# A change to a kernel

A Trainium2 kernel in Tile. Each change is traced through the code before it is run; then its result is given, and at the end why.

## The inputs

From the reference program:

~~~python
D_MODEL = 2048
BATCH = 1
SEQ = 256
DEPTH = 1
N_META = 16
GDN_HEADS = 16
GDN_DK = 128
GDN_DV = 128
CONV_K = 4
CHUNK = 64
FOX_HEADS = 16
FOX_DH = 128
Q_BLOCK = 128
D_FF = 4 * D_MODEL
NORM_EPS = 1e-6
GDN_QK = GDN_HEADS * GDN_DK
GDN_V = GDN_HEADS * GDN_DV
GDN_CONV_DIM = 2 * GDN_QK + GDN_V
FOX_W = FOX_HEADS * FOX_DH
IN_SPLITS = (GDN_CONV_DIM, GDN_V, GDN_HEADS, GDN_HEADS, 3 * FOX_W, FOX_HEADS, D_MODEL, D_MODEL)
N_IN = sum(IN_SPLITS)
IN_SPLIT_IDX = tuple(int(i) for i in np.cumsum(IN_SPLITS)[:-1])
kernel_name = "gdn_fox_gated_hybrid_block"
_drawn_inputs = setup_inputs
def setup_inputs(seed: int = 0) -> dict:
    key = jax.random.key(seed)
    ks = jax.random.split(key, 20)
    f32 = jnp.float32
    nrm = lambda k, shape, scale: jax.random.normal(k, shape, f32) * scale
    gain = lambda k, shape: 1.0 + 0.02 * jax.random.normal(k, shape, f32)
    x = nrm(ks[0], (BATCH, SEQ, D_MODEL), 1.0)
    meta_tokens = nrm(ks[1], (N_META, D_MODEL), 1.0)
    mix_norm_g = gain(ks[2], (DEPTH, D_MODEL))
    w_in = nrm(ks[3], (DEPTH, D_MODEL, N_IN), D_MODEL ** -0.5)
    conv_w = nrm(ks[4], (DEPTH, CONV_K, GDN_CONV_DIM), CONV_K ** -0.5)
    a_log = jnp.log(jax.random.uniform(ks[5], (DEPTH, GDN_HEADS), f32, 1.0, 16.0))
    dt = jnp.exp(jax.random.uniform(ks[6], (DEPTH, GDN_HEADS), f32, math.log(1e-3), math.log(1e-1)))
    dt_bias = dt + jnp.log(-jnp.expm1(-dt))
    gdn_norm_g = gain(ks[7], (DEPTH, GDN_DV))
    w_o_gdn = nrm(ks[8], (DEPTH, GDN_V, D_MODEL), GDN_V ** -0.5)
    fox_q_norm_g = gain(ks[9], (DEPTH, FOX_DH))
    fox_k_norm_g = gain(ks[10], (DEPTH, FOX_DH))
    fox_f_bias = jax.random.uniform(ks[11], (DEPTH, FOX_HEADS), f32, 3.0, 6.0)
    w_o_fox = nrm(ks[12], (DEPTH, FOX_W, D_MODEL), FOX_W ** -0.5)
    w_out = nrm(ks[13], (DEPTH, D_MODEL, D_MODEL), D_MODEL ** -0.5)
    mlp_norm_g = gain(ks[14], (DEPTH, D_MODEL))
    w_up = nrm(ks[15], (DEPTH, D_MODEL, D_FF), D_MODEL ** -0.5)
    w_down = nrm(ks[16], (DEPTH, D_FF, D_MODEL), D_FF ** -0.5)
    final_norm_g = gain(ks[17], (D_MODEL,))
    return {"x": x, "meta_tokens": meta_tokens, "mix_norm_g": mix_norm_g, "w_in": w_in,
            "conv_w": conv_w, "a_log": a_log, "dt_bias": dt_bias, "gdn_norm_g": gdn_norm_g,
            "w_o_gdn": w_o_gdn, "fox_q_norm_g": fox_q_norm_g, "fox_k_norm_g": fox_k_norm_g,
            "fox_f_bias": fox_f_bias, "w_o_fox": w_o_fox, "w_out": w_out, "mlp_norm_g": mlp_norm_g,
            "w_up": w_up, "w_down": w_down, "final_norm_g": final_norm_g}
def setup_inputs(seed=0):
    import zlib
    import numpy as np
    out = dict(_drawn_inputs(seed))
    spreads = {}
    factors = {'mix_norm_g': 4.657,
     'gdn_norm_g': 8.0,
     'fox_q_norm_g': 8.0,
     'fox_k_norm_g': 8.0,
     'mlp_norm_g': 12.695,
     'final_norm_g': 7.906}
    for name, (base, spread) in spreads.items():
        noise = np.random.default_rng([zlib.crc32(name.encode()), seed]).standard_normal(out[name].shape)
        drawn = base * np.exp(spread * noise) if base else spread * noise
        out[name] = __import__('jax').numpy.asarray(drawn.astype(out[name].dtype))
    for name, factor in factors.items():
        out[name] = (out[name] * factor).astype(out[name].dtype)
    return out
~~~

## The kernel

This version passes the check below. Parts that the changes do not touch are left out, as marked.

~~~python
from contextlib import ExitStack
import concourse.bass as bass
import concourse.tile as tile
from concourse import mybir
from concourse.masks import make_identity
from concourse._compat import with_exitstack
F32 = mybir.dt.float32
F32R = mybir.dt.float32r
BF16 = mybir.dt.bfloat16
AF = mybir.ActivationFunctionType
ALU = mybir.AluOpType
AX = mybir.AxisListType
P = 128
D = 2048
KT = D // P
NM = 16
T = NM + 256
H = 16
DFF = 4 * D
EPS = 1e-6
NEG = -1e30
TMP_BUFS = {"t128": 18, "t272": 10, "t512": 4}
C_Q, C_K, C_V, C_Z = 0, 2048, 4096, 6144
C_B, C_FQ, C_FK, C_FV, C_F = 8192, 8224, 10272, 12320, 14368
C_GA, C_GB = 14384, 16432
@with_exitstack
def hybrid_block(ctx: ExitStack, tc: tile.TileContext, x, meta_tokens, mix_norm_g, w_in, conv_w, a_log,
# ... lines 28 to 31 left out
    xf = x.rearrange("b s d -> (b s) d")
    outf = out.rearrange("b s d -> (b s) d")
    win = w_in.rearrange("l k n -> (l k) n")
# ... lines 35 to 38 left out
    wdn = w_down.rearrange("l k n -> (l k) n")
    const = ctx.enter_context(tc.tile_pool(name="const", bufs=1))
    big = ctx.enter_context(tc.tile_pool(name="big", bufs=7))
    tmp = ctx.enter_context(tc.tile_pool(name="tmp", bufs=1, reuse_waits="tile"))
    wraw = ctx.enter_context(tc.tile_pool(name="wraw", bufs=3))
    wspl = ctx.enter_context(tc.tile_pool(name="wspl", bufs=3))
    dram = ctx.enter_context(tc.tile_pool(name="dram", bufs=1, space=bass.MemoryType.DRAM))
    psA = ctx.enter_context(tc.tile_pool(name="psA", bufs=4, space=bass.MemoryType.PSUM))
    psS = ctx.enter_context(tc.tile_pool(name="psS", bufs=4, space=bass.MemoryType.PSUM))
    def tt(shape, name, dtype=F32):
        n = 1
        for d in shape[1:]:
            n *= d
        for size, tag in ((128, "t128"), (272, "t272"), (512, "t512")):
            if n <= size:
                return tmp.tile(shape, dtype, name=name, tag=tag, bufs=TMP_BUFS[tag])
        raise ValueError(n)
    def big_tile(shape, name, dtype=F32):
        return big.tile(shape, dtype, name=name, tag="big")
    def ps_tile():
        return psS.tile([P, 512], F32, name="ps", tag="ps")
    def acc_tile():
        return psA.tile([P, 512], F32, name="acc", tag="acc")
    act, dve, pe, pool = nc.scalar, nc.vector, nc.tensor, nc.gpsimd
    def acopy(out, in_, scale=1.0):
        act.activation(out=out, in_=in_, func=AF.Copy, scale=scale)
    def f(ap):
        return ap.bitcast(F32)
    tasks = []
    done = set()
    def pump():
        for g in list(tasks):
            try:
                next(g)
            except StopIteration:
                tasks.remove(g)
    def drain():
        while tasks:
            pump()
    def until(*names):
        while not all(n in done for n in names):
            yield
    def pause(n):
        for _ in range(n):
            yield
    def split(raw, nk, ncol):
        wh = wspl.tile([P, nk, ncol], F32R, name="wh", tag="wh")
        wl = wspl.tile([P, nk, ncol], F32R, name="wl", tag="wl")
        with tc.high_priority():
            acopy(wh, raw)
            dve.tensor_tensor(out=wl, in0=raw, in1=f(wh), op=ALU.subtract)
        return wh, wl
    def stream(w, c0, ncol, nkt, k0=0):
        per = 2048 // ncol
        wv = w.rearrange("(kt p) n -> p kt n", p=P)
        for a in range(0, nkt, per):
            raw = wraw.tile([P, per, ncol], F32, name="raw", tag="raw")
            nc.sync.dma_start(out=raw, in_=wv[:, k0 + a:k0 + a + per, c0:c0 + ncol])
            half = per // 2
            for b in range(2):
                wh, wl = split(raw[:, b * half:(b + 1) * half, :], half, ncol)
                for i in range(half):
                    yield a + b * half + i, wh[:, i, :], wl[:, i, :]
    def gemm_ws(w, c0, uh_, ul_, n0, n1):
        n = n1 - n0
        accs = [acc_tile(), acc_tile()]
        for kt, wh, wl in stream(w, c0, 256, KT):
            for c in range(2):
                s = slice(c * P, (c + 1) * P)
                o = accs[c][:, 0:n]
                pe.matmul(o, wh[:, s], uh_[:, kt, n0:n1], start=(kt == 0), stop=False)
                pe.matmul(o, wh[:, s], ul_[:, kt, n0:n1], start=False, stop=False)
                pe.matmul(o, wl[:, s], uh_[:, kt, n0:n1], start=False, stop=(kt == KT - 1))
            pump()
        return accs
    def gemm_ts(w, c0, lh, ll, nkt, k0=0):
        accs = [acc_tile(), acc_tile()]
        for kt, wh, wl in stream(w, c0, 512, nkt, k0):
            for t in range(2):
                a, b = lh(kt, t), ll(kt, t)
                pe.matmul(accs[t], a, wh, start=(kt == 0), stop=False)
                pe.matmul(accs[t], a, wl, start=False, stop=False)
                pe.matmul(accs[t], b, wh, start=False, stop=(kt == nkt - 1))
            pump()
        return accs
    X = big_tile([P, 2, D], "X")
    Xm = big_tile([NM, D], "Xm")
    nc.sync.dma_start(out=Xm, in_=meta_tokens)
    for t in range(2):
        for i in range(2):
            s = slice(i * 1024, (i + 1) * 1024)
            nc.sync.dma_start(out=X[:, t, s], in_=xf[t * P:(t + 1) * P, s])
    pa = tt([35, P], "pa")
    act.dma_start(out=pa[0:16], in_=mix_norm_g.rearrange("l (a p) -> (l a) p", p=P))
    act.dma_start(out=pa[16:32], in_=mlp_norm_g.rearrange("l (a p) -> (l a) p", p=P))
    act.dma_start(out=pa[32:33], in_=gdn_norm_g)
    act.dma_start(out=pa[33:34], in_=fox_q_norm_g)
    act.dma_start(out=pa[34:35], in_=fox_k_norm_g)
    bc = const.tile([P, 3, H], F32, name="bc")
    act.dma_start(out=bc[:, 0, :], in_=a_log.partition_broadcast(P))
    act.dma_start(out=bc[:, 1, :], in_=dt_bias.partition_broadcast(P))
    act.dma_start(out=bc[:, 2, :], in_=fox_f_bias.partition_broadcast(P))
    rawS = wraw.tile([P, KT, 48], F32, name="rawS", tag="raw")
    wv = win.rearrange("(kt p) n -> p kt n", p=P)
    act.dma_start(out=rawS[:, :, 0:32], in_=wv[:, :, C_B:C_B + 32])
    act.dma_start(out=rawS[:, :, 32:48], in_=wv[:, :, C_F:C_F + 16])
    pb = [tt([96, P], f"pb{i}") for i in range(2)]
    cwv = conv_w.rearrange("l t (c p) -> (l t c) p", p=P)
    for i in range(2):
        act.dma_start(out=pb[i], in_=cwv[i * 96:(i + 1) * 96, :])
    rs = const.tile([P, 3], F32, name="rs")
    dve.memset(rs, 1.0)
    ident = const.tile([P, P], F32, name="ident")
    make_identity(nc, ident)
    nh = const.tile([P, 48], F32, name="nh")
    dve.memset(nh, -0.5)
    ph = const.tile([P, 48], F32, name="ph")
    dve.memset(ph, 0.5)
    ones = const.tile([P, P], F32, name="ones")
    dve.memset(ones, 1.0)
    identb = const.tile([P, P], BF16, name="identb")
    dve.tensor_copy(out=identb, in_=ident)
    ut = const.tile([P, P], F32, name="ut")
    pool.affine_select(out=ut, in_=ones, compare_op=ALU.is_ge, fill=0.0, base=0,
                       pattern=[[1, P]], channel_multiplier=-1)
    mask_up = const.tile([P, P], F32, name="mask_up")
    dve.tensor_scalar(out=mask_up, in0=ut, scalar1=-1.0, scalar2=-NEG, op0=ALU.add, op1=ALU.mult)
    maskb = const.tile([P, P], BF16, name="maskb")
    pool.memset(maskb, 0.0)
    pool.affine_select(out=maskb, in_=maskb, compare_op=ALU.is_ge, fill=NEG, base=0,
                       pattern=[[-1, P]], channel_multiplier=1)
    def powc(out, in_, e):
        pool.tensor_tensor(out=out, in0=in_, in1=e, op=ALU.pow)
    pT = const.tile([P, 35], F32, name="pT")
    ps = ps_tile()
    pe.transpose(out=ps[:, 0:35], in_=pa, identity=ident[:35, :35])
    dve.tensor_copy(out=pT, in_=ps[:, 0:35])
    gqk = const.tile([P, 1], F32, name="gqk")
    dve.tensor_tensor(out=gqk, in0=pT[:, 33:34], in1=pT[:, 34:35], op=ALU.mult)
    rp = const.tile([P, 2, 2], F32, name="rp")
    U = big_tile([P, 2, D], "U")
    Um = big_tile([NM, D], "Um")
    act.activation(out=Um, in_=Xm, func=AF.Square, accum_out=rs[:NM, 0:1])
    for t in range(2):
        act.activation(out=U[:, t, 0:1024], in_=X[:, t, 0:1024], func=AF.Square, accum_out=rp[:, t, 0:1])
        dve.scalar_tensor_tensor(out=U[:, t, 1024:D], in0=X[:, t, 1024:D], scalar=1.0, in1=X[:, t, 1024:D],
                                 op0=ALU.mult, op1=ALU.mult, accum_out=rp[:, t, 1:2])
    dve.tensor_tensor(out=rs[:, 1:3], in0=rp[:, :, 0], in1=rp[:, :, 1], op=ALU.add)
    dve.tensor_scalar(out=rs, in0=rs, scalar1=1.0 / D, scalar2=EPS, op0=ALU.mult, op1=ALU.add)
    powc(rs, rs, nh[:, 0:3])
    for i in range(2):
        s = slice(i * 1024, (i + 1) * 1024)
        acopy(Um[:, s], Xm[:, s], scale=rs[:NM, 0:1])
        acopy(U[:, 1, s], X[:, 1, s], scale=rs[:, 2:3])
        dve.tensor_scalar(out=U[:, 0, s], in0=X[:, 0, s], scalar1=rs[:, 1:2], scalar2=None, op0=ALU.mult)
    uh = big_tile([P, KT, T], "uh", F32R)
    ul = big_tile([P, KT, T], "ul", F32R)
    for kt in range(KT):
        s = slice(kt * P, (kt + 1) * P)
        ps = ps_tile() if kt % 2 else acc_tile()
# ... lines 199 to 205 left out
    cwT = const.tile([P, 4, 48], F32, name="cwT")
    ps = ps_tile()
# ... lines 208 to 211 left out
    sm = const
    wh, wl = split(rawS, KT, 48)
    acc = acc_tile()
    for kt in range(KT):
# ... lines 216 to 219 left out
    gt = sm.tile([P, 3, 48], F32, name="gt")
    beta = sm.tile([P, 3, H], F32, name="beta")
    vv = sm.tile([P, 3, 32], F32, name="vv")
    ea = sm.tile([P, H], F32, name="ea")
    e1 = sm.tile([P, 3, 32], F32, name="e1")
    e2 = sm.tile([P, 3, 32], F32, name="e2")
    e3 = sm.tile([P, 3, 32], F32, name="e3")
    gl = sm.tile([P, 3, 32], F32, name="gl")
    G = sm.tile([P, 3, 32], F32, name="G")
    Gl = sm.tile([P, 2, H], F32, name="Gl")
    eGl = sm.tile([P, 2, H], F32, name="eGl")
    kds = sm.tile([P, 2, H], F32, name="kds")
    eG = sm.tile([P, 2, H], F32, name="eG")
    neG = sm.tile([P, 2, H], F32, name="neG")
    DTm = const.tile([NM, H, NM], F32, name="DTm")
    DT = big_tile([P, 2, H, P], "DT")
    def decay(dst, gcol, n):
        np_, nh_ = dst.partition_size(), dst.shape[1]
        dve.tensor_tensor(out=dst, in0=dst, in1=gcol.rearrange("p (h o) -> p h o", o=1).broadcast_to([np_, nh_, n]),
                          op=ALU.subtract)
        dve.tensor_tensor(out=dst, in0=dst,
                          in1=mask_up[:np_, 0:n].rearrange("p (o i) -> p o i", o=1).broadcast_to([np_, nh_, n]),
                          op=ALU.add)
        act.activation(out=dst, in_=dst, func=AF.Exp)
    dG = dram.tile([32, T], F32, name="dG")
    def gates(acc):
        gs = tt([48, T], "cv")
        acopy(gs, acc[:48, 0:T])
        yield
        ps = ps_tile()
# ... lines 250 to 299 left out
        ps = ps_tile()
# ... lines 301 to 317 left out
    tasks.append(gates(acc))
    def conv_silu(dst, acc, ct, n, lead):
        w = [cwT[:, k, ct:ct + 1] for k in range(4)]
        cv = tt([P, T], "cv")
        m = n - lead
        with tc.high_priority():
            conv_taps(cv, acc, w, n, m, lead)
        act.activation(out=dst, in_=cv[:, 0:m], func=AF.Silu)
    def conv_taps(cv, acc, w, n, m, lead):
        acopy(cv[:, 0:m], acc[:, lead:n], scale=w[3])
        for d in range(1, 4):
            off = max(0, d - lead)
            dve.scalar_tensor_tensor(out=cv[:, off:m], in0=acc[:, lead + off - d:n - d], scalar=w[3 - d],
                                     in1=cv[:, off:m], op0=ALU.mult, op1=ALU.add)
    kT = big_tile([P, H, T], "kT")
    XT = big_tile([P, H, 2, P], "XT")
    XTm = const.tile([NM, H, NM], F32, name="XTm")
    ssk = sm.tile([P, 3, H], F32, name="ssk")
    dve.memset(ssk, 1.0)
    cst = sm.tile([P, 3, H], F32, name="cst")
    nrk = sm.tile([P, 3, H], F32, name="nrk")
    chunks = ((0, NM), (NM, NM + P), (NM + P, T))
    def trans3(dst, src):
        pe.transpose(out=dst[:NM, 0:P], in_=src[:, 0:NM], identity=ident)
        for t in range(2):
            pe.transpose(out=dst[:, (1 + t) * P:(2 + t) * P], in_=src[:, NM + t * P:NM + (t + 1) * P], identity=ident)
    def sumsq3(ps, dst, h):
        jk = tt([P, P], "jk")
        act.activation(out=jk[:NM], in_=ps[:NM, 0:P], func=AF.Square, accum_out=dst[:NM, 0, h:h + 1])
        for t in range(2):
            act.activation(out=jk, in_=ps[:, (1 + t) * P:(2 + t) * P], func=AF.Square,
                           accum_out=dst[:, 1 + t, h:h + 1])
    XT3 = XT.rearrange("p h t i -> p (h t) i")
    HT = 2 * H
    q = [slice(32 * b, 32 * b + 32) for b in range(4)]
    lo, hi = slice(0, 64), slice(64, 128)
    def substitute(N, Y, W, n, np_):
        pool.memset(Y, 0.0)
        pool.memset(Y.rearrange("p a b -> p (a b)")[:, ::n + 1], 1.0)
        for c in range(n - 1, 0, -1):
            w = n - c
            wv_ = W[:, 0:c * w].rearrange("p (a b) -> p a b", a=c)
            dve.tensor_tensor(out=wv_, in0=N[:, 0:c, c:c + 1].broadcast_to([np_, c, w]),
                              in1=Y[:, c:c + 1, c:n].broadcast_to([np_, c, w]), op=ALU.mult)
            dve.tensor_tensor(out=Y[:, 0:c, c:n], in0=Y[:, 0:c, c:n], in1=wv_, op=ALU.subtract)
            yield
    def invert():
        I = big_tile([P, 4352], "I")
        N3 = I[:, 0:1024].rearrange("p (r c) -> p r c", c=32)
        Y3 = I[:, 1024:2048].rearrange("p (r c) -> p r c", c=32)
        YT = I[:, 2048:4096].rearrange("p (a c) -> p a c", c=64)
        dA = dram.tile([P, HT, 32], F32, name="dA")
# ... lines 370 to 376 left out
        dY = dram.tile([2, 4, HT, 32, 32], F32, name="dY")
# ... lines 378 to 429 left out
    def invert_meta():
        dAm = dram.tile([NM, H, NM], F32, name="dAm")
        pool.dma_start(out=dAm, in_=XTm)
        Nm = tt([H, NM, NM], "Nm")
        pool.dma_start(out=Nm, in_=dAm.rearrange("j h i -> h j i"))
        yield from pause(20)
        Ym = tt([H, NM, NM], "Ym")
        yield from substitute(Nm, Ym, tt([H, 128], "Wm"), NM, H)
        dYm = dram.tile([H, NM, NM], F32, name="dYm")
        pool.dma_start(out=dYm, in_=Ym)
        pool.dma_start(out=XTm, in_=dYm.rearrange("h j i -> j h i"))
        yield from pause(8)
        done.add("XTm")
    def key_pair(hp, accs):
        for c in range(2):
            h = 2 * hp + c
            conv_silu(kT[:, h, :], accs[c], 16 + h, T, 0)
        yield from pause(4)
        for c in range(2):
            h = 2 * hp + c
            ps = ps_tile()
            trans3(ps, kT[:, h, :])
            sumsq3(ps, ssk, h)
        yield from pause(2)
        yield from until("DT")
        hs = slice(2 * hp, 2 * hp + 2)
        dve.tensor_scalar(out=nrk[:, :, hs], in0=ssk[:, :, hs], scalar1=EPS, scalar2=None, op0=ALU.add)
        dve.reciprocal(out=cst[:, :, hs], in_=nrk[:, :, hs])
        dve.tensor_tensor(out=cst[:, :, hs], in0=cst[:, :, hs], in1=beta[:, :, hs], op=ALU.mult)
        for c in range(2):
            h = 2 * hp + c
            ps = ps_tile()
            k0 = kT[:, h, 0:NM]
            pe.matmul(ps[:NM, 256:256 + NM], k0, k0, start=True, stop=True)
            for t in range(2):
                kk = kT[:, h, NM + t * P:NM + (t + 1) * P]
                pe.matmul(ps[:, t * P:(t + 1) * P], kk, kk, start=True, stop=True)
            dve.scalar_tensor_tensor(out=XTm[:, h, :], in0=ps[:NM, 256:256 + NM], scalar=cst[:NM, 0, h:h + 1],
                                     in1=DTm[:, h, :], op0=ALU.mult, op1=ALU.mult)
            for t in range(2):
                dve.scalar_tensor_tensor(out=XT[:, h, t, :], in0=ps[:, t * P:(t + 1) * P],
                                         scalar=cst[:, 1 + t, h:h + 1], in1=DT[:, t, h, :],
                                         op0=ALU.mult, op1=ALU.mult)
        yield
        if hp == H // 2 - 1:
            dve.tensor_tensor(out=kds, in0=kds, in1=cst[:, 0:2, :], op=ALU.mult)
            powc(nrk, nrk, ph.rearrange("p (a b) -> p a b", a=3))
            tasks.append(invert())
            tasks.append(invert_meta())
            done.add("k")
    for hp in range(H // 2):
        accs = gemm_ws(win, C_K + hp * 256, uh, ul, 0, T)
        tasks.append(key_pair(hp, accs))
    QT = big_tile([P, H, 256], "QT")
    ssq = sm.tile([P, 2, H], F32, name="ssq")
    oss = sm.tile([P, 2, H], F32, name="oss")
    def query_pair(hp, accs):
        for c in range(2):
            conv_silu(QT[:, 2 * hp + c, :], accs[c], 2 * hp + c, 260, 4)
        yield from pause(4)
        ps = ps_tile()
        for c in range(2):
            for t in range(2):
                pe.transpose(out=ps[:, (2 * c + t) * P:(2 * c + t + 1) * P],
                             in_=QT[:, 2 * hp + c, t * P:(t + 1) * P], identity=ident)
        for c in range(2):
            for t in range(2):
                jk = tt([P, P], "jk")
                act.activation(out=jk, in_=ps[:, (2 * c + t) * P:(2 * c + t + 1) * P], func=AF.Square,
                               accum_out=ssq[:, t, 2 * hp + c:2 * hp + c + 1])
    for hp in range(H // 2):
        accs = gemm_ws(win, C_Q + hp * 256, uh, ul, 12, T)
        tasks.append(query_pair(hp, accs))
    o = big_tile([P, 2, H, P], "o")
    def value_head(h, acc):
        vt = tt([P, T], "vt")
        conv_silu(vt, acc, 32 + h, T, 0)
        kk = [kT[:, h, NM + t * P:NM + (t + 1) * P] for t in range(2)]
        qq = [QT[:, h, t * P:(t + 1) * P] for t in range(2)]
        yield from pause(4)
        yield from until("k", "XT", "XTm")
        ps = ps_tile()
        trans3(ps, vt)
        vm = tt([NM, P], "vm")
        V = tt([P, 2, P], "V")
        dve.tensor_scalar(out=vm, in0=ps[:NM, 0:P], scalar1=nrk[:NM, 0, h:h + 1], scalar2=None, op0=ALU.mult)
        dve.tensor_tensor(out=V, in0=ps[:, P:3 * P].rearrange("p (t d) -> p t d", t=2),
                          in1=nrk[:, 1:3, h:h + 1].broadcast_to([P, 2, P]), op=ALU.mult)
        ps = ps_tile()
        pe.transpose(out=ps[:NM, 0:P], in_=kT[:, h, 0:NM], identity=ident)
        pe.transpose(out=ps[:, P:2 * P], in_=kk[0], identity=ident)
        kdm = tt([NM, P], "kdm")
        acopy(kdm, ps[:NM, 0:P], scale=kds[:NM, 0, h:h + 1])
        kd = tt([P, P], "kd")
        acopy(kd, ps[:, P:2 * P], scale=kds[:, 1, h:h + 1])
        yield from pause(2)
        ps = ps_tile()
        pe.matmul(ps[:NM, 0:P], XTm[:, h, :], vm, start=True, stop=True)
        ym = tt([NM, P], "ym")
        acopy(ym, ps[:NM, 0:P])
        yield from pause(2)
        ps = ps_tile()
        pe.matmul(ps[:, 0:P], kdm, ym, start=True, stop=True)
        S = tt([P, P], "S")
        acopy(S, ps[:, 0:P])
        yield from pause(2)
        ps = ps_tile()
        for t in range(2):
            pe.matmul(ps[:, t * P:(t + 1) * P], kk[t], qq[t], start=True, stop=True)
        kq = tt([P, 2, P], "kq")
        for t in range(2):
            dve.scalar_tensor_tensor(out=kq[:, t, :], in0=ps[:, t * P:(t + 1) * P],
                                     scalar=cst[:, 1 + t, h:h + 1], in1=DT[:, t, h, :],
                                     op0=ALU.mult, op1=ALU.mult)
        for t in range(2):
            psa, psb = ps_tile(), ps_tile()
            pe.matmul(psb[:, 0:P], kk[t], S, start=True, stop=True)
            pe.matmul(psa[:, 0:P], qq[t], S, start=True, stop=True)
            rhs = tt([P, P], "rhs")
            dve.scalar_tensor_tensor(out=rhs, in0=psb[:, 0:P], scalar=neG[:, t, h:h + 1], in1=V[:, t, :],
                                     op0=ALU.mult, op1=ALU.add)
            acopy(o[:, t, h, :], psa[:, 0:P], scale=eG[:, t, h:h + 1])
            yield from pause(2)
# ... lines 553 to 556 left out
            yield from pause(2)
# ... lines 558 to 561 left out
            if t == 0:
# ... lines 563 to 565 left out
                S = S2
            dve.tensor_tensor(out=o[:, t, h, :], in0=ps[:, 0:P], in1=o[:, t, h, :], op=ALU.add)
            jk = tt([P, P], "jk")
            act.activation(out=jk, in_=o[:, t, h, :], func=AF.Square, accum_out=oss[:, t, h:h + 1])
            yield from pause(2)
    for hp in range(H // 2):
        accs = gemm_ws(win, C_V + hp * 256, uh, ul, 0, T)
        for c in range(2):
            tasks.append(value_head(2 * hp + c, accs[c]))
# ... lines 575 to 577 left out
    NC = big_tile([P, H, T], "NC")
    pool.dma_start(out=NC, in_=dG[H:2 * H, :].partition_broadcast(P))
    RK = big_tile([P, H, T], "RK")
    ssf = sm.tile([P, 3, H], F32, name="ssf")
    dve.memset(ssf, 1.0)
    dR = dram.tile([H, T], F32, name="dR")
    def fox_keys(hp, accs):
        for c in range(2):
            acopy(kf[:, 2 * hp + c, :], accs[c][:, 0:T])
        yield from pause(2)
        for c in range(2):
            h = 2 * hp + c
            ps = ps_tile()
            trans3(ps, kf[:, h, :])
            sumsq3(ps, ssf, h)
        yield from pause(2)
        if hp % 2:
            h4 = slice(2 * hp - 2, 2 * hp + 2)
            rk = tt([P, 3, 4], "rk")
            dve.tensor_scalar(out=rk, in0=ssf[:, :, h4], scalar1=1.0 / P, scalar2=EPS, op0=ALU.mult, op1=ALU.add)
            powc(rk, rk, nh[:, 0:12].rearrange("p (a b) -> p a b", a=3))
            yield from pause(8)
            ps = ps_tile()
            pe.matmul(ps[:4, 0:NM], rk[:NM, 0, :], ident[:NM, :NM], start=True, stop=True)
            for t in range(2):
                pe.matmul(ps[:4, NM + t * P:NM + (t + 1) * P], rk[:, 1 + t, :], ident, start=True, stop=True)
            rrow = tt([4, T], "rrow")
            dve.tensor_copy(out=rrow, in_=ps[:4, 0:T])
            pool.dma_start(out=dR[h4], in_=rrow)
            pool.dma_start(out=RK[:, h4, :], in_=dR[h4].partition_broadcast(P))
            yield from pause(8)
            for h in range(2 * hp - 2, 2 * hp + 2):
                dve.scalar_tensor_tensor(out=kf[:, h, :], in0=kf[:, h, :], scalar=gqk, in1=RK[:, h, :],
                                         op0=ALU.mult, op1=ALU.mult)
                yield
            done.add(f"fk{hp // 2}")
    for hp in range(H // 2):
        accs = gemm_ws(win, C_FK + hp * 256, uh, ul, 0, T)
# ... lines 616 to 618 left out
    def fox_q(qf, rq, accs):
# ... lines 620 to 631 left out
        dve.tensor_scalar(out=rq, in0=rq, scalar1=EPS * P, scalar2=None, op0=ALU.add)
        powc(rq, rq, nh[:, 0:4])
    rng = (slice(0, 144), slice(144, 416))
    def fox_head(h, qf, rq, acc):
        vt = tt([P, T], "vt")
        acopy(vt, acc[:, 0:T])
        ps = ps_tile()
        pe.matmul(ps[:, 0:144], qf[:, 0:P], kf[:, h, 0:144], start=True, stop=False)
        pe.matmul(ps[:, 16:144], identb, maskb, start=False, stop=True)
        pe.matmul(ps[:, 144:416], qf[:, P:256], kf[:, h, :], start=True, stop=False)
        pe.matmul(ps[:, 288:416], identb, maskb, start=False, stop=True)
        tl = tt([P, 416], "tl")
        nm = tt([P, 2], "nm")
        su = tt([P, 2], "su")
        for t in range(2):
            dve.scalar_tensor_tensor(out=tl[:, rng[t]], in0=ps[:, rng[t]], scalar=rq[:, t:t + 1],
                                     in1=NC[:, h, 0:144 + 128 * t], op0=ALU.mult, op1=ALU.add)
            dve.tensor_reduce(out=nm[:, t:t + 1], in_=tl[:, rng[t]], axis=AX.X, op=ALU.max, negate=True)
            act.activation(out=tl[:, rng[t]], in_=tl[:, rng[t]], func=AF.Exp, bias=nm[:, t:t + 1],
                           accum_out=su[:, t:t + 1])
        yield from pause(2)
        ps = ps_tile()
        trans3(ps, vt)
        vn = tt([P, 2, P], "vn")
        vnm = tt([NM, P], "vnm")
        acopy(vn.rearrange("p t d -> p (t d)"), ps[:, P:3 * P])
        acopy(vnm, ps[:NM, 0:P])
        yield
        dve.reciprocal(out=su, in_=su)
        for t in range(2):
            dve.tensor_scalar(out=tl[:, rng[t]], in0=tl[:, rng[t]], scalar1=su[:, t:t + 1], scalar2=None,
                              op0=ALU.mult)
        yield from pause(4)
        ps, ps2 = ps_tile(), ps_tile()
        pe.transpose(out=ps[:, 0:128], in_=tl[:, 16:144], identity=ident)
        pe.transpose(out=ps[:, 128:256], in_=tl[:, 160:288], identity=ident)
        pe.transpose(out=ps[:, 256:384], in_=tl[:, 288:416], identity=ident)
        pe.transpose(out=ps2[:NM, 0:128], in_=tl[:, 0:16], identity=ident)
        pe.transpose(out=ps2[:NM, 128:256], in_=tl[:, 144:160], identity=ident)
        pt = tt([P, 384], "pt")
        ptm = tt([NM, 256], "ptm")
        acopy(pt, ps[:, 0:384])
        dve.tensor_copy(out=ptm, in_=ps2[:NM, 0:256])
        yield from pause(2)
        ps = ps_tile()
        pe.matmul(ps[:, 0:256], vn[:, 0, :], pt[:, 0:256], start=True, stop=False)
        pe.matmul(ps[:, 0:256], vnm, ptm, start=False, stop=False)
        pe.matmul(ps[:, 128:256], vn[:, 1, :], pt[:, 256:384], start=False, stop=True)
        acopy(ybh[:, h, :], ps[:, 0:256])
        dve.tensor_tensor(out=ybl[:, h, :], in0=ps[:, 0:256], in1=f(ybh[:, h, :]), op=ALU.subtract)
    for hp in range(H // 2):
        accs = gemm_ws(win, C_FQ + hp * 256, uh, ul, NM, T)
# ... lines 684 to 686 left out
        accs = gemm_ws(win, C_FV + hp * 256, uh, ul, 0, T)
# ... lines 688 to 691 left out
    fac = sm.tile([P, 2, H], F32, name="fac")
# ... lines 693 to 697 left out
    def ul_t(m, off):
        return lambda kt, t: m[:, kt, off + t * P:off + (t + 1) * P]
# ... lines 700 to 703 left out
        accs = gemm_ts(win, C_Z + n * 512, ul_t(uh, NM), ul_t(ul, NM), KT)
# ... lines 705 to 727 left out
    mT = big_tile([P, KT, 256], "mT")
    def to_T(dh, dl, src, n, scale):
        for i in range(2):
            ps = ps_tile()
            for j in range(2):
                for t in range(2):
                    pe.transpose(out=ps[:, (2 * j + t) * P:(2 * j + t + 1) * P],
                                 in_=src[t][:, (2 * i + j) * P:(2 * i + j + 1) * P], identity=ident)
            psv = ps.rearrange("p (h t) -> p h t", h=2)
            hs = slice(4 * n + 2 * i, 4 * n + 2 * i + 2)
            if scale is None:
                acopy(dh[:, hs, :], psv)
            else:
                for j in range(2):
                    k = 4 * n + 2 * i + j
                    acopy(dh[:, k, :], psv[:, j, :], scale=scale(k))
                    dve.scalar_tensor_tensor(out=dl[:, k, :], in0=psv[:, j, :], scalar=scale(k), in1=f(dh[:, k, :]),
                                             op0=ALU.mult, op1=ALU.subtract)
    for n in range(4):
        accs = gemm_ts(win, C_GA + n * 512, ul_t(uh, NM), ul_t(ul, NM), KT)
# ... lines 748 to 752 left out
        accs = gemm_ts(wog, n * 512, ul_t(yah, 0), ul_t(yal, 0), KT)
        for t in range(2):
            dve.tensor_tensor(out=sga[t], in0=accs[t], in1=sga[t], op=ALU.mult)
        accs = gemm_ts(win, C_GB + n * 512, ul_t(uh, NM), ul_t(ul, NM), KT)
# ... lines 757 to 761 left out
        accs = gemm_ts(wof, n * 512, ul_t(ybh, 0), ul_t(ybl, 0), KT)
# ... lines 763 to 772 left out
    hm = big_tile([P, 2, D], "hm")
# ... lines 774 to 777 left out
    mss = sm.tile([P, 2, 4], F32, name="mss")
    for n in range(4):
        accs = gemm_ts(wot, n * 512, ul_t(mh, 0), ul_t(ml, 0), KT)
        ns = slice(n * 512, (n + 1) * 512)
        for t in range(2):
            dve.tensor_tensor(out=hm[:, t, ns], in0=accs[t], in1=hm[:, t, ns], op=ALU.add)
            jk = tt([P, 512], "sg")
            act.activation(out=jk, in_=hm[:, t, ns], func=AF.Square, accum_out=mss[:, t, n:n + 1])
        to_T(vh, vl, [hm[:, t, ns] for t in range(2)], n, lambda k: pT[:, 16 + k:17 + k])
    def rstd(ss, name):
        r = sm.tile([P, 2], F32, name=name)
        dve.tensor_reduce(out=r, in_=ss, axis=AX.X, op=ALU.add)
        dve.tensor_scalar(out=r, in0=r, scalar1=1.0 / D, scalar2=EPS, op0=ALU.mult, op1=ALU.add)
        powc(r, r, nh[:, 0:2])
        return r
    r2 = rstd(mss, "r2")
    ps = ps_tile()
# ... lines 795 to 798 left out
    RB = const.tile([P, 256], F32, name="RB")
    dve.tensor_copy(out=RB, in_=ps[:, 0:256])
    dbg("hm", hm)
    fss = sm.tile([P, 2, 4], F32, name="fss")
    for a in range(2):
        h1h = [big_tile([P, 16, 256], f"h1h{i}", F32R) for i in range(2)]
        h1l = [big_tile([P, 16, 256], f"h1l{i}", F32R) for i in range(2)]
# ... lines 806 to 816 left out
        if a == 1:
            gF = big_tile([P, D], "gF")
            pool.dma_start(out=gF, in_=final_norm_g.rearrange("(o d) -> o d", o=1).partition_broadcast(P))
        def hsel(m):
            return lambda kt, t: m[kt // 16][:, kt % 16, t * P:(t + 1) * P]
        for n in range(4):
            accs = gemm_ts(wdn, n * 512, hsel(h1h), hsel(h1l), 32, k0=a * 32)
            ns = slice(n * 512, (n + 1) * 512)
            for t in range(2):
                dve.tensor_tensor(out=hm[:, t, ns], in0=accs[t], in1=hm[:, t, ns], op=ALU.add)
                if a == 1:
                    jk = tt([P, 512], "sg")
                    act.activation(out=jk, in_=hm[:, t, ns], func=AF.Square, accum_out=fss[:, t, n:n + 1])
    rf = rstd(fss, "rf")
    for t in range(2):
        for n in range(2):
            ns = slice(n * 1024, (n + 1) * 1024)
            dve.scalar_tensor_tensor(out=hm[:, t, ns], in0=hm[:, t, ns], scalar=rf[:, t:t + 1], in1=gF[:, ns],
                                     op0=ALU.mult, op1=ALU.mult)
            (nc.sync if n else nc.scalar).dma_start(out=outf[t * P:(t + 1) * P, ns], in_=hm[:, t, ns])
_INS = ['x', 'meta_tokens', 'mix_norm_g', 'w_in', 'conv_w', 'a_log', 'dt_bias', 'gdn_norm_g', 'w_o_gdn',
        'fox_q_norm_g', 'fox_k_norm_g', 'fox_f_bias', 'w_o_fox', 'w_out', 'mlp_norm_g', 'w_up', 'w_down',
        'final_norm_g']
def kernel(**inputs):
# ... lines 841 to 847 left out
    for name in _INS:
        a = _np.ascontiguousarray(inputs[name])
        arrays[f"in_{name}_dram"] = a
        args.append(nc.dram_tensor(f"in_{name}_dram", a.shape, _mybir.dt.from_np(a.dtype), kind="ExternalInput").ap())
    args.append(nc.dram_tensor("out_0_dram", (1, 256, 2048), _mybir.dt.float32, kind="ExternalOutput").ap())
# ... lines 853 to 857 left out
~~~

## The check

Each version is built for the chip and then run in the instruction-level simulator with its race detector on. The run must end, and the outputs must be finite and agree with the reference within bounds. A version can fail by a data race, a semaphore race, a deadlock, NaN or inf, wrong values, a read of memory that it has not written, or a refusal by the build. The simulator fills memory that was never written with NaN and refuses most reads of bytes that still belong to an earlier tile. Tile gives a tile its slot at its first write; tiles of one tag take their slots in the order in which the code first writes them, while other ready work may be reordered; a deadlock over slots is found when the kernel is built.

## Change 1, to the kernel above

~~~diff
--- before.py
+++ after.py
@@ -19,7 +19,7 @@
 DFF = 4 * D
 EPS = 1e-6
 NEG = -1e30
-TMP_BUFS = {"t128": 18, "t272": 10, "t512": 4}
+TMP_BUFS = {"t128": 12, "t272": 10, "t512": 4}
 C_Q, C_K, C_V, C_Z = 0, 2048, 4096, 6144
 C_B, C_FQ, C_FK, C_FV, C_F = 8192, 8224, 10272, 12320, 14368
 C_GA, C_GB = 14384, 16432
@@ -111,56 +111,56 @@
                 pe.matmul(o, wl[:, s], uh_[:, kt, n0:n1], start=False, stop=(kt == KT - 1))
             pump()
         return accs
-    def gemm_ts(w, c0, lh, ll, nkt, k0=0):
+    def gemm_ts(w, c0, lh, ll, nkt, k0=0, last=0, finish=None):
         accs = [acc_tile(), acc_tile()]
+        def step(kt, wh, wl, t):
+            a, b = lh(kt, t), ll(kt, t)
+            pe.matmul(accs[t], a, wh, start=(kt == 0), stop=False)
+            pe.matmul(accs[t], a, wl, start=False, stop=False)
+            pe.matmul(accs[t], b, wh, start=False, stop=(kt == nkt - 1))
+        held = []
         for kt, wh, wl in stream(w, c0, 512, nkt, k0):
+            if kt >= nkt - last:
+                held.append((kt, wh, wl))
+                continue
             for t in range(2):
-                a, b = lh(kt, t), ll(kt, t)
-                pe.matmul(accs[t], a, wh, start=(kt == 0), stop=False)
-                pe.matmul(accs[t], a, wl, start=False, stop=False)
-                pe.matmul(accs[t], b, wh, start=False, stop=(kt == nkt - 1))
+                step(kt, wh, wl, t)
             pump()
+        for t in range(2) if held else ():
+            for kt, wh, wl in held:
+                step(kt, wh, wl, t)
+            finish(t, accs[t])
         return accs
-    X = big_tile([P, 2, D], "X")
-    Xm = big_tile([NM, D], "Xm")
-    nc.sync.dma_start(out=Xm, in_=meta_tokens)
-    for t in range(2):
-        for i in range(2):
-            s = slice(i * 1024, (i + 1) * 1024)
-            nc.sync.dma_start(out=X[:, t, s], in_=xf[t * P:(t + 1) * P, s])
-    pa = tt([35, P], "pa")
-    act.dma_start(out=pa[0:16], in_=mix_norm_g.rearrange("l (a p) -> (l a) p", p=P))
-    act.dma_start(out=pa[16:32], in_=mlp_norm_g.rearrange("l (a p) -> (l a) p", p=P))
-    act.dma_start(out=pa[32:33], in_=gdn_norm_g)
-    act.dma_start(out=pa[33:34], in_=fox_q_norm_g)
-    act.dma_start(out=pa[34:35], in_=fox_k_norm_g)
-    bc = const.tile([P, 3, H], F32, name="bc")
-    act.dma_start(out=bc[:, 0, :], in_=a_log.partition_broadcast(P))
-    act.dma_start(out=bc[:, 1, :], in_=dt_bias.partition_broadcast(P))
-    act.dma_start(out=bc[:, 2, :], in_=fox_f_bias.partition_broadcast(P))
-    rawS = wraw.tile([P, KT, 48], F32, name="rawS", tag="raw")
-    wv = win.rearrange("(kt p) n -> p kt n", p=P)
-    act.dma_start(out=rawS[:, :, 0:32], in_=wv[:, :, C_B:C_B + 32])
-    act.dma_start(out=rawS[:, :, 32:48], in_=wv[:, :, C_F:C_F + 16])
-    pb = [tt([96, P], f"pb{i}") for i in range(2)]
-    cwv = conv_w.rearrange("l t (c p) -> (l t c) p", p=P)
-    for i in range(2):
-        act.dma_start(out=pb[i], in_=cwv[i * 96:(i + 1) * 96, :])
     rs = const.tile([P, 3], F32, name="rs")
     dve.memset(rs, 1.0)
-    ident = const.tile([P, P], F32, name="ident")
-    make_identity(nc, ident)
     nh = const.tile([P, 48], F32, name="nh")
     dve.memset(nh, -0.5)
     ph = const.tile([P, 48], F32, name="ph")
     dve.memset(ph, 0.5)
     ones = const.tile([P, P], F32, name="ones")
     dve.memset(ones, 1.0)
-    identb = const.tile([P, P], BF16, name="identb")
-    dve.tensor_copy(out=identb, in_=ident)
+    ident = const.tile([P, P], F32, name="ident")
+    make_identity(nc, ident)
+    pa = tt([35, P], "pa")
+    pool.dma_start(out=pa[0:16], in_=mix_norm_g.rearrange("l (a p) -> (l a) p", p=P))
+    pool.dma_start(out=pa[16:32], in_=mlp_norm_g.rearrange("l (a p) -> (l a) p", p=P))
+    pool.dma_start(out=pa[32:33], in_=gdn_norm_g)
+    pool.dma_start(out=pa[33:34], in_=fox_q_norm_g)
+    pool.dma_start(out=pa[34:35], in_=fox_k_norm_g)
+    X = big_tile([P, 2, D], "X")
+    Xm = big_tile([NM, D], "Xm")
+    nc.sync.dma_start(out=Xm, in_=meta_tokens)
+    for t in range(2):
+        nc.sync.dma_start(out=X[:, t, :], in_=xf[t * P:(t + 1) * P, :])
+    rawS = wraw.tile([P, KT, 48], F32, name="rawS", tag="raw")
+    wv = win.rearrange("(kt p) n -> p kt n", p=P)
+    nc.sync.dma_start(out=rawS[:, :, 0:32], in_=wv[:, :, C_B:C_B + 32])
+    nc.sync.dma_start(out=rawS[:, :, 32:48], in_=wv[:, :, C_F:C_F + 16])
     ut = const.tile([P, P], F32, name="ut")
     pool.affine_select(out=ut, in_=ones, compare_op=ALU.is_ge, fill=0.0, base=0,
                        pattern=[[1, P]], channel_multiplier=-1)
+    identb = const.tile([P, P], BF16, name="identb")
+    dve.tensor_copy(out=identb, in_=ident)
     mask_up = const.tile([P, P], F32, name="mask_up")
     dve.tensor_scalar(out=mask_up, in0=ut, scalar1=-1.0, scalar2=-NEG, op0=ALU.add, op1=ALU.mult)
     maskb = const.tile([P, P], BF16, name="maskb")
@@ -186,11 +186,19 @@
     dve.tensor_tensor(out=rs[:, 1:3], in0=rp[:, :, 0], in1=rp[:, :, 1], op=ALU.add)
     dve.tensor_scalar(out=rs, in0=rs, scalar1=1.0 / D, scalar2=EPS, op0=ALU.mult, op1=ALU.add)
     powc(rs, rs, nh[:, 0:3])
+    bc = const.tile([P, 3, H], F32, name="bc")
+    pool.dma_start(out=bc[:, 0, :], in_=a_log.partition_broadcast(P))
+    pool.dma_start(out=bc[:, 1, :], in_=dt_bias.partition_broadcast(P))
+    pool.dma_start(out=bc[:, 2, :], in_=fox_f_bias.partition_broadcast(P))
+    pb = [tt([96, P], f"pb{i}") for i in range(2)]
+    cwv = conv_w.rearrange("l t (c p) -> (l t c) p", p=P)
     for i in range(2):
-        s = slice(i * 1024, (i + 1) * 1024)
-        acopy(Um[:, s], Xm[:, s], scale=rs[:NM, 0:1])
+        pool.dma_start(out=pb[i], in_=cwv[i * 96:(i + 1) * 96, :])
+    for i in range(4):
+        s = slice(i * 512, (i + 1) * 512)
+        dve.tensor_scalar(out=Um[:, s], in0=Xm[:, s], scalar1=rs[:NM, 0:1], scalar2=None, op0=ALU.mult)
+        dve.tensor_scalar(out=U[:, 0, s], in0=X[:, 0, s], scalar1=rs[:, 1:2], scalar2=None, op0=ALU.mult)
         acopy(U[:, 1, s], X[:, 1, s], scale=rs[:, 2:3])
-        dve.tensor_scalar(out=U[:, 0, s], in0=X[:, 0, s], scalar1=rs[:, 1:2], scalar2=None, op0=ALU.mult)
     uh = big_tile([P, KT, T], "uh", F32R)
     ul = big_tile([P, KT, T], "ul", F32R)
     for kt in range(KT):
@@ -331,7 +339,8 @@
                                      in1=cv[:, off:m], op0=ALU.mult, op1=ALU.add)
     kT = big_tile([P, H, T], "kT")
     XT = big_tile([P, H, 2, P], "XT")
-    XTm = const.tile([NM, H, NM], F32, name="XTm")
+    XTm = const.tile([P, H, NM], F32, name="XTm")
+    pool.memset(XTm, 0.0)
     ssk = sm.tile([P, 3, H], F32, name="ssk")
     dve.memset(ssk, 1.0)
     cst = sm.tile([P, 3, H], F32, name="cst")
@@ -429,7 +438,7 @@
         done.add("XT")
     def invert_meta():
         dAm = dram.tile([NM, H, NM], F32, name="dAm")
-        pool.dma_start(out=dAm, in_=XTm)
+        pool.dma_start(out=dAm, in_=XTm[:NM])
         Nm = tt([H, NM, NM], "Nm")
         pool.dma_start(out=Nm, in_=dAm.rearrange("j h i -> h j i"))
         yield from pause(20)
@@ -437,7 +446,7 @@
         yield from substitute(Nm, Ym, tt([H, 128], "Wm"), NM, H)
         dYm = dram.tile([H, NM, NM], F32, name="dYm")
         pool.dma_start(out=dYm, in_=Ym)
-        pool.dma_start(out=XTm, in_=dYm.rearrange("h j i -> j h i"))
+        pool.dma_start(out=XTm[:NM], in_=dYm.rearrange("h j i -> j h i"))
         yield from pause(8)
         done.add("XTm")
     def key_pair(hp, accs):
@@ -464,7 +473,7 @@
             for t in range(2):
                 kk = kT[:, h, NM + t * P:NM + (t + 1) * P]
                 pe.matmul(ps[:, t * P:(t + 1) * P], kk, kk, start=True, stop=True)
-            dve.scalar_tensor_tensor(out=XTm[:, h, :], in0=ps[:NM, 256:256 + NM], scalar=cst[:NM, 0, h:h + 1],
+            dve.scalar_tensor_tensor(out=XTm[:NM, h, :], in0=ps[:NM, 256:256 + NM], scalar=cst[:NM, 0, h:h + 1],
                                      in1=DTm[:, h, :], op0=ALU.mult, op1=ALU.mult)
             for t in range(2):
                 dve.scalar_tensor_tensor(out=XT[:, h, t, :], in0=ps[:, t * P:(t + 1) * P],
@@ -501,54 +510,55 @@
         accs = gemm_ws(win, C_Q + hp * 256, uh, ul, 12, T)
         tasks.append(query_pair(hp, accs))
     o = big_tile([P, 2, H, P], "o")
+    vms, kdms, yms = [[const.tile([P, P], F32, name=f"{n}{i}") for i in range(3)] for n in ("vm", "kdm", "ym")]
+    for m in vms + kdms + yms:
+        pool.memset(m, 0.0)
     def value_head(h, acc):
         vt = tt([P, T], "vt")
         conv_silu(vt, acc, 32 + h, T, 0)
         kk = [kT[:, h, NM + t * P:NM + (t + 1) * P] for t in range(2)]
         qq = [QT[:, h, t * P:(t + 1) * P] for t in range(2)]
-        yield from pause(4)
+        yield from pause(4 + 5 * (h % 2))
         yield from until("k", "XT", "XTm")
         ps = ps_tile()
         trans3(ps, vt)
-        vm = tt([NM, P], "vm")
+        vm, kdm, ym = vms[h % 3], kdms[h % 3], yms[h % 3]
         V = tt([P, 2, P], "V")
-        dve.tensor_scalar(out=vm, in0=ps[:NM, 0:P], scalar1=nrk[:NM, 0, h:h + 1], scalar2=None, op0=ALU.mult)
+        dve.tensor_scalar(out=vm[:NM], in0=ps[:NM, 0:P], scalar1=nrk[:NM, 0, h:h + 1], scalar2=None, op0=ALU.mult)
         dve.tensor_tensor(out=V, in0=ps[:, P:3 * P].rearrange("p (t d) -> p t d", t=2),
                           in1=nrk[:, 1:3, h:h + 1].broadcast_to([P, 2, P]), op=ALU.mult)
         ps = ps_tile()
         pe.transpose(out=ps[:NM, 0:P], in_=kT[:, h, 0:NM], identity=ident)
         pe.transpose(out=ps[:, P:2 * P], in_=kk[0], identity=ident)
-        kdm = tt([NM, P], "kdm")
-        acopy(kdm, ps[:NM, 0:P], scale=kds[:NM, 0, h:h + 1])
+        acopy(kdm[:NM], ps[:NM, 0:P], scale=kds[:NM, 0, h:h + 1])
         kd = tt([P, P], "kd")
         acopy(kd, ps[:, P:2 * P], scale=kds[:, 1, h:h + 1])
         yield from pause(2)
         ps = ps_tile()
         pe.matmul(ps[:NM, 0:P], XTm[:, h, :], vm, start=True, stop=True)
-        ym = tt([NM, P], "ym")
-        acopy(ym, ps[:NM, 0:P])
+        acopy(ym[:NM], ps[:NM, 0:P])
+        ps = ps_tile()
+        for t in range(2):
+            pe.matmul(ps[:, t * P:(t + 1) * P], kk[t], qq[t], start=True, stop=True)
+        kq = tt([P, 2, P], "kq")
+        for t in range(2):
+            dve.scalar_tensor_tensor(out=kq[:, t, :], in0=ps[:, t * P:(t + 1) * P],
+                                     scalar=cst[:, 1 + t, h:h + 1], in1=DT[:, t, h, :],
+                                     op0=ALU.mult, op1=ALU.mult)
         yield from pause(2)
         ps = ps_tile()
         pe.matmul(ps[:, 0:P], kdm, ym, start=True, stop=True)
         S = tt([P, P], "S")
         acopy(S, ps[:, 0:P])
         yield from pause(2)
-        ps = ps_tile()
-        for t in range(2):
-            pe.matmul(ps[:, t * P:(t + 1) * P], kk[t], qq[t], start=True, stop=True)
-        kq = tt([P, 2, P], "kq")
-        for t in range(2):
-            dve.scalar_tensor_tensor(out=kq[:, t, :], in0=ps[:, t * P:(t + 1) * P],
-                                     scalar=cst[:, 1 + t, h:h + 1], in1=DT[:, t, h, :],
-                                     op0=ALU.mult, op1=ALU.mult)
-        for t in range(2):
-            psa, psb = ps_tile(), ps_tile()
-            pe.matmul(psb[:, 0:P], kk[t], S, start=True, stop=True)
-            pe.matmul(psa[:, 0:P], qq[t], S, start=True, stop=True)
+        for t in range(2):
+            ps = ps_tile()
+            pe.matmul(ps[:, 0:P], kk[t], S, start=True, stop=True)
+            pe.matmul(ps[:, P:2 * P], qq[t], S, start=True, stop=True)
             rhs = tt([P, P], "rhs")
-            dve.scalar_tensor_tensor(out=rhs, in0=psb[:, 0:P], scalar=neG[:, t, h:h + 1], in1=V[:, t, :],
+            dve.scalar_tensor_tensor(out=rhs, in0=ps[:, 0:P], scalar=neG[:, t, h:h + 1], in1=V[:, t, :],
                                      op0=ALU.mult, op1=ALU.add)
-            acopy(o[:, t, h, :], psa[:, 0:P], scale=eG[:, t, h:h + 1])
+            acopy(o[:, t, h, :], ps[:, P:2 * P], scale=eG[:, t, h:h + 1])
             yield from pause(2)
             ps = ps_tile()
             pe.matmul(ps[:, 0:P], XT[:, h, t, :], rhs, start=True, stop=True)
@@ -632,6 +642,10 @@
         dve.tensor_scalar(out=rq, in0=rq, scalar1=EPS * P, scalar2=None, op0=ALU.add)
         powc(rq, rq, nh[:, 0:4])
     rng = (slice(0, 144), slice(144, 416))
+    vnms = vms[0:2]
+    ptms = [const.tile([P, 256], F32, name=f"ptm{i}") for i in range(2)]
+    for m in ptms:
+        pool.memset(m, 0.0)
     def fox_head(h, qf, rq, acc):
         vt = tt([P, T], "vt")
         acopy(vt, acc[:, 0:T])
@@ -653,9 +667,9 @@
         ps = ps_tile()
         trans3(ps, vt)
         vn = tt([P, 2, P], "vn")
-        vnm = tt([NM, P], "vnm")
+        vnm, ptm = vnms[h % 2], ptms[h % 2]
         acopy(vn.rearrange("p t d -> p (t d)"), ps[:, P:3 * P])
-        acopy(vnm, ps[:NM, 0:P])
+        acopy(vnm[:NM], ps[:NM, 0:P])
         yield
         dve.reciprocal(out=su, in_=su)
         for t in range(2):
@@ -669,9 +683,8 @@
         pe.transpose(out=ps2[:NM, 0:128], in_=tl[:, 0:16], identity=ident)
         pe.transpose(out=ps2[:NM, 128:256], in_=tl[:, 144:160], identity=ident)
         pt = tt([P, 384], "pt")
-        ptm = tt([NM, 256], "ptm")
         acopy(pt, ps[:, 0:384])
-        dve.tensor_copy(out=ptm, in_=ps2[:NM, 0:256])
+        dve.tensor_copy(out=ptm[:NM], in_=ps2[:NM, 0:256])
         yield from pause(2)
         ps = ps_tile()
         pe.matmul(ps[:, 0:256], vn[:, 0, :], pt[:, 0:256], start=True, stop=False)
@@ -784,13 +797,13 @@
             jk = tt([P, 512], "sg")
             act.activation(out=jk, in_=hm[:, t, ns], func=AF.Square, accum_out=mss[:, t, n:n + 1])
         to_T(vh, vl, [hm[:, t, ns] for t in range(2)], n, lambda k: pT[:, 16 + k:17 + k])
-    def rstd(ss, name):
-        r = sm.tile([P, 2], F32, name=name)
+    def rstd(ss, name, n):
+        r = sm.tile([P, n], F32, name=name)
         dve.tensor_reduce(out=r, in_=ss, axis=AX.X, op=ALU.add)
         dve.tensor_scalar(out=r, in0=r, scalar1=1.0 / D, scalar2=EPS, op0=ALU.mult, op1=ALU.add)
-        powc(r, r, nh[:, 0:2])
+        powc(r, r, nh[:, 0:n])
         return r
-    r2 = rstd(mss, "r2")
+    r2 = rstd(mss, "r2", 2)
     ps = ps_tile()
     for t in range(2):
         rb = tt([P, P], "rb")
@@ -819,21 +832,34 @@
             pool.dma_start(out=gF, in_=final_norm_g.rearrange("(o d) -> o d", o=1).partition_broadcast(P))
         def hsel(m):
             return lambda kt, t: m[kt // 16][:, kt % 16, t * P:(t + 1) * P]
+        if a == 0:
+            for n in range(4):
+                accs = gemm_ts(wdn, n * 512, hsel(h1h), hsel(h1l), 32)
+                ns = slice(n * 512, (n + 1) * 512)
+                for t in range(2):
+                    dve.tensor_tensor(out=hm[:, t, ns], in0=accs[t], in1=hm[:, t, ns], op=ALU.add)
+            continue
+        def residual(t, n, acc):
+            ns = slice(n * 512, (n + 1) * 512)
+            dve.tensor_tensor(out=hm[:, t, ns], in0=acc, in1=hm[:, t, ns], op=ALU.add)
+            jk = tt([P, 512], "sg")
+            act.activation(out=jk, in_=hm[:, t, ns], func=AF.Square, accum_out=fss[:, t, n:n + 1])
+            dve.tensor_tensor(out=hm[:, t, ns], in0=hm[:, t, ns], in1=gF[:, ns], op=ALU.mult)
+        def finish(t, acc):
+            residual(t, 3, acc)
+            r = rstd(fss[:, t:t + 1, :], f"rf{t}", 1)
+            for n in range(4):
+                ns = slice(n * 512, (n + 1) * 512)
+                if n % 2:
+                    acopy(hm[:, t, ns], hm[:, t, ns], scale=r)
+                else:
+                    dve.tensor_scalar(out=hm[:, t, ns], in0=hm[:, t, ns], scalar1=r, scalar2=None, op0=ALU.mult)
+                (nc.scalar if n % 2 else nc.sync).dma_start(out=outf[t * P:(t + 1) * P, ns], in_=hm[:, t, ns])
         for n in range(4):
-            accs = gemm_ts(wdn, n * 512, hsel(h1h), hsel(h1l), 32, k0=a * 32)
-            ns = slice(n * 512, (n + 1) * 512)
-            for t in range(2):
-                dve.tensor_tensor(out=hm[:, t, ns], in0=accs[t], in1=hm[:, t, ns], op=ALU.add)
-                if a == 1:
-                    jk = tt([P, 512], "sg")
-                    act.activation(out=jk, in_=hm[:, t, ns], func=AF.Square, accum_out=fss[:, t, n:n + 1])
-    rf = rstd(fss, "rf")
-    for t in range(2):
-        for n in range(2):
-            ns = slice(n * 1024, (n + 1) * 1024)
-            dve.scalar_tensor_tensor(out=hm[:, t, ns], in0=hm[:, t, ns], scalar=rf[:, t:t + 1], in1=gF[:, ns],
-                                     op0=ALU.mult, op1=ALU.mult)
-            (nc.sync if n else nc.scalar).dma_start(out=outf[t * P:(t + 1) * P, ns], in_=hm[:, t, ns])
+            accs = gemm_ts(wdn, n * 512, hsel(h1h), hsel(h1l), 32, k0=32, last=4 if n == 3 else 0, finish=finish)
+            if n < 3:
+                for t in range(2):
+                    residual(t, n, accs[t])
 _INS = ['x', 'meta_tokens', 'mix_norm_g', 'w_in', 'conv_w', 'a_log', 'dt_bias', 'gdn_norm_g', 'w_o_gdn',
         'fox_q_norm_g', 'fox_k_norm_g', 'fox_f_bias', 'w_o_fox', 'w_out', 'mlp_norm_g', 'w_up', 'w_down',
         'final_norm_g']
~~~

### Trace

1. The hunks, in order.
- `TMP_BUFS` t128 goes from 18 to 12.
- `gemm_ts` gains `last`, `finish` and a `held` list over `wh`/`wl` (tags in wspl, 3 bufs).
- The prologue is reordered. Small loads move to the Pool or SP queue, and X loads become one per t.
- `bc` and `pb` loads move after `powc(rs...)`, and the U/Um scaling runs in four 512-wide slices.
- `XTm` grows to 128 partitions with a memset; its DMAs and its write in `key_pair` take `[:NM]`.
- `value_head` uses nine const tiles in `vms`, `kdms`, `yms`. `kq` moves earlier, and psa/psb become one bank.
- `fox_head` uses `vnms = vms[0:2]` and two const `ptms`.
- `rstd` takes a width. The last down projection uses `residual` and `finish`, and the output goes out in 512-wide pieces.

2. Held weights: do they need more than three slots? With ncol 512, `per` is 4 and `half` is 2. `last=4` with nkt 32 holds kt 28..31, which is one raw tile and two splits. So two `wh` and two `wl` are held, below 3. For each t the matmuls run kt 28, 29, 30, 31, and `stop` falls at 31. Both accumulators have `start` at kt 0, in separate banks. The order of sums is unchanged. `t in range(2) if held else ()` is valid and skips `finish` when nothing is held.

3. Prologue: is anything read before its write? `ones` is memset before `ut`, `ident` is made before `identb`, and `pa` is loaded before its transpose. `rs` is memset before the accumulators write it. `pb` and `bc` are now loaded before the omitted code after `uh`, where `cwT` is built. The first `big` writes remain X then Xm. Plain fp32 loads on the Pool queue need no cast. These moves close.

4. XTm: are rows 16..127 defined? `pool.memset(XTm, 0.0)` covers all of them. `key_pair` and the return DMA of `invert_meta` write only `[:NM]`. The matmul `XTm[:, h, :]` against `vm` has K=128 on both sides and M=16, matching `ps[:NM, 0:P]`. Rows above 15 of both operands are finite zeros.

5. Rotating buffers: can head h+3 overwrite head h's data in code order? Even heads pause 4, write vm/kdm on pump 5, read vm and write ym on pump 7, and read kdm/ym on pump 9. Odd heads do this on pumps 10, 12 and 14. Each pair is appended 16 pumps after the last.
- Head 0 finishes with its buffer on pump 9; head 3 writes on 16+10 = 26.
- Head 7 (buffer 1) writes on 48+10 = 58; head 4 was done on 32+9 = 41.
- Head 15 (buffer 0) writes on 112+10 = 122; head 12 was done on 96+9 = 105.

A burst after `until("k", "XT", "XTm")` would break this if XT came after head 3 was ready. XT has 128 query pumps plus about 40 before that. `invert` is partly left out, so its length is not settled here. `invert_meta` needs about 20+15+8 pumps, which is comfortable.

6. The merged PSUM tile: `ps[:, 0:P]` and `ps[:, P:2 * P]` are two complete groups, each `start=True, stop=True`, in one bank. By the Trainium skill's PSUM page, a `first_mm` clears bits and not data. The first product therefore survives, since nothing accumulates onto it later. Two readers on different engines share the bank; Tile orders same-bank pairs.

7. Slots of t128: vm, kdm and ym leave the tag. One head keeps kd, S, rhs and S2, plus jk and a tile in the omitted lines, about five live. Two overlapping heads stay near ten, against 12. `gates` and parts of `value_head` are left out, so the peak there is not fully visible. For t272 a pair has vt, V and kq with short cv tiles, about eight against 10.

8. Fox head: `vnm` is written on pump 3, `ptm` on pump 8, and both are read on pump 10. A pair appears once per FQ plus FV projection, 32 pumps. `h % 2` separates the two heads. The zero rows of `vms[0]` and `vms[1]` are never written by value heads, which use `vm[:NM]`. Values close.

9. Tail: `fss[:, t:t+1, :]` is [P,1,4], reduced to r [P,1]; `nh[:, 0:1]` matches. Multiplying `hm` by gF after the Square leaves the sum of squares intact, and `residual(t, 3, acc)` fills the fourth column before `rstd`. Scaling by r afterwards gives the same product.

10. Space: does the const growth fit? New tiles are 9 × 512 = 4608 B and 2 × 1024 = 2048 B, so 6656 B. The t128 cut returns 6 × 512 = 3072 B. Net growth is 3584 B per partition. XTm keeps 1024 B, because small tiles already reserve all partitions. The total is close, so it is added up in bytes:
- big: largest tile 16 × 272 × 4 = 17408; × 7 = 121856.
- wraw: 2048 × 4 = 8192; × 3 = 24576.
- wspl: 1024 × 4 = 4096; × 3 × 2 tags = 24576.
- tmp after: 12 × 512 + 10 × 1088 + 4 × 2048 = 6144 + 10880 + 8192 = 25216.

These sum to 196224.

11. Const tiles printed before the change:
- rs 12, ident 512, nh and ph 384, ones 512, ut 512, mask_up 512, maskb and identb 512: 2956.
- pT 140, gqk 4, rp 16, bc 192, cwT 768: 4076.
- gt 576, beta 192, vv 384, ea 64, e1..e3 1152, gl and G 768: 7212.
- five [P,2,H] tiles 640, DTm 1024, XTm 1024: 9900.
- ssk, cst, nrk 576, ssq and oss 256, ssf 192, fac 128: 11052.
- mss 32, r2 8, RB 1024, fss 32, rf 8: 12156.

Before: 196224 + 3072 + 12156 = 211452 B. After: 196224 + 12156 + 6656 = 215036 B, before padding and any unprinted const tile.

12. The limit: the Trainium skill's SBUF page gives 224 KiB less 16 KiB of descriptor scratch, about 208 KiB. The old total fits with about 1,400 B left; the new one is about 2,200 B over. Could tiles share? The nine names `vm0`..`ym2` and `ptm0`, `ptm1` differ, and the const pool stays open to the end. They need separate storage, since all are live together. The only escape is a smaller scratch set in the omitted lines of `kernel`, which are not guessed at.

13. Weighing: the data paths, matmul shapes, buffer rotation and held weights all close on the printed lines, apart from the unseen length of `invert`. The space sum does not close. It would be met at build time, before any run. The forecast is that the build runs out of SBUF.

Verdict before the run: the build refuses it (chance of passing: 30 in 100).

### Result

The version was refused by the build.

~~~text
ValueError: Not enough space for pool "wspl" with 24 kb per partition, max_allocated=0 in MemoryType.SB. There was 21.6875 kb per partition left
  Pool allocated at kernel.py:44
  line 880, in kernel: hybrid_block(tc, *args)
~~~

## Why change 1 failed

Another version passed the same check. Against the failing version (the hunks that bear on the fault; 5 others are left out):

~~~diff
--- before.py
+++ after.py
@@ -19,7 +19,7 @@
 DFF = 4 * D
 EPS = 1e-6
 NEG = -1e30
-TMP_BUFS = {"t128": 12, "t272": 10, "t512": 4}
+TMP_BUFS = {"t128": 10, "t272": 10, "t512": 4}
 C_Q, C_K, C_V, C_Z = 0, 2048, 4096, 6144
 C_B, C_FQ, C_FK, C_FV, C_F = 8192, 8224, 10272, 12320, 14368
 C_GA, C_GB = 14384, 16432
@@ -510,19 +510,20 @@
         accs = gemm_ws(win, C_Q + hp * 256, uh, ul, 12, T)
         tasks.append(query_pair(hp, accs))
     o = big_tile([P, 2, H, P], "o")
-    vms, kdms, yms = [[const.tile([P, P], F32, name=f"{n}{i}") for i in range(3)] for n in ("vm", "kdm", "ym")]
+    vms, kdms, yms = [[const.tile([P, P], F32, name=f"{n}{i}") for i in range(2)] for n in ("vm", "kdm", "ym")]
     for m in vms + kdms + yms:
         pool.memset(m, 0.0)
     def value_head(h, acc):
+        pace = 2 if h < H - 2 else 1
         vt = tt([P, T], "vt")
         conv_silu(vt, acc, 32 + h, T, 0)
         kk = [kT[:, h, NM + t * P:NM + (t + 1) * P] for t in range(2)]
         qq = [QT[:, h, t * P:(t + 1) * P] for t in range(2)]
-        yield from pause(4 + 5 * (h % 2))
+        yield from pause(4 + 5 * (pace - 1) * (h % 2))
         yield from until("k", "XT", "XTm")
         ps = ps_tile()
         trans3(ps, vt)
-        vm, kdm, ym = vms[h % 3], kdms[h % 3], yms[h % 3]
+        vm, kdm, ym = vms[h % 2], kdms[h % 2], yms[h % 2]
         V = tt([P, 2, P], "V")
         dve.tensor_scalar(out=vm[:NM], in0=ps[:NM, 0:P], scalar1=nrk[:NM, 0, h:h + 1], scalar2=None, op0=ALU.mult)
         dve.tensor_tensor(out=V, in0=ps[:, P:3 * P].rearrange("p (t d) -> p t d", t=2),
~~~

The message comes from an SBUF space total. Pool `wspl` needs 24 KiB (1024 × 4 × 3 slots × 2 tags = 24576 B) and finds 21.6875 KiB, or 22208 B, so 2368 B are missing. The change adds nine `[P, P]` F32 tiles through `for i in range(3)` over vm, kdm and ym (4608 B), and two `[P, 256]` `ptms` (2048 B). All sit in `const`, which has `bufs=1` and gives each name its own bytes. Cutting `"t128": 18` to 12 returns only 6 × 512 = 3072 B. Net growth is at least 3584 B, more than the earlier kernel had spare. `wspl` is named as the pool that no longer fits; its own tiles did not grow.

The rule is the message's; the SBUF page's 224 − 16 = 208 KiB gives the limit that the sum comes close to.

The repair cures it. `"t128": 10` returns 1024 B and `range(2)` drops three tiles, 1536 B. Together 2560 B covers 2368 B with 192 B left. Indexing by `h % 2` follows from having two buffers.

On a chip. The build refuses this version, so no program exists and nothing reaches a chip.

The trace in hindsight. The forecast was right. Steps 10 to 12 decided it, and their listed sums recount correctly. Their shortfall of about 2,200 B is a little below the message's 2368 B. 32-byte padding of small tiles and `rf0`, `rf1` in place of `rf` explain the difference.

Step 3, "The first `big` writes remain X then Xm": the DMA into Xm comes first in both versions.

Step 5, "XT has 128 query pumps": `tasks.append(invert())` runs on the last key pair's eighth pump, leaving 120.

Steps 5 and 7 leaned on left-out lines. The result settles the doubt about the scratch size in step 12. That step's reason "since all are live together" is false: the `kdms` and `yms` serve only the value heads, and `ptms` only the fox heads. They need separate bytes because each is a separately named tile of the `const` pool, which stays open to the end. Slot peaks and rotation were not run in this version; the passing version fits t128 with 10 slots.

To carry over. When a change turns rotating temporaries into separately named tiles of a `bufs=1` pool, add up every pool per partition, padding small tiles to 32 bytes, and compare the slots given back with the bytes added.
